# A change to a kernel

A Trainium2 kernel in Tile. Each change is traced through the code before it is run; then its result is given, and at the end why.

## The reference

~~~python
import jax, jax.numpy as jnp
from jax import lax
import numpy as np
D_MODEL = 1024
BATCH = 1
SEQ = 2048
DEPTH = 1
CHUNK = 64
N_MIXERS = 2
CONV_WIDTH = 3
N_HEADS = 16
HEAD_DIM = D_MODEL // N_HEADS
LEFT_CHUNKS = 8
BAND = (LEFT_CHUNKS + 1) * CHUNK
MAX_REL_DIST = 256
N_REL = 2 * MAX_REL_DIST + 1
D_FF = (((8 * D_MODEL + 2) // 3 + 255) // 256) * 256
N_CONV_LAYERS = (DEPTH + N_MIXERS - 1) // N_MIXERS
N_ATTN_LAYERS = DEPTH // N_MIXERS
N_ADA = 6
RMS_EPS = 1e-6
NEG_INF = -1e30
kernel_name = "hybrid_conv_chunkattn_sandwich_adaln"
def rms_norm(x, g):
    xf = x.astype(jnp.float32)
    y = xf * lax.rsqrt(jnp.mean(xf * xf, axis=-1, keepdims=True) + RMS_EPS)
    return (y * g.astype(jnp.float32)).astype(x.dtype)
def modulate(h, shift, scale):
    return h * (1.0 + scale[:, None, :]) + shift[:, None, :]
def short_conv_mixer(h, w_in, w_conv, w_out):
    d = h.shape[-1]
    bcv = h @ w_in
    gate_b, gate_c, v = jnp.split(bcv, 3, axis=-1)
    u = gate_c * v
    conv = lax.conv_general_dilated(
        u, w_conv[:, None, :].astype(u.dtype),
        window_strides=(1,), padding=[(CONV_WIDTH - 1, 0)],
        dimension_numbers=("NWC", "WIO", "NWC"), feature_group_count=d)
    return (gate_b * conv) @ w_out
def _rel_bias_index():
    qi = np.arange(CHUNK)[:, None]
    kj = np.arange(BAND)[None, :]
    dist = qi + LEFT_CHUNKS * CHUNK - kj
    return (np.clip(dist, -MAX_REL_DIST, MAX_REL_DIST) + MAX_REL_DIST).astype(np.int32)
def chunked_rel_attention(h, w_qkv, rel_bias, w_out):
    b, s, d = h.shape
    n_chunks = s // CHUNK
    qkv = (h @ w_qkv).reshape(b, s, 3, N_HEADS, HEAD_DIM)
    q = qkv[:, :, 0] * (HEAD_DIM ** -0.5)
    k = qkv[:, :, 1]
    v = qkv[:, :, 2]
    pad = ((0, 0), (LEFT_CHUNKS * CHUNK, 0), (0, 0), (0, 0))
    k_pad = jnp.pad(k, pad)
    v_pad = jnp.pad(v, pad)
    q_chunks = q.reshape(b, n_chunks, CHUNK, N_HEADS, HEAD_DIM).transpose(1, 0, 2, 3, 4)
    bias = rel_bias.astype(jnp.float32)[:, jnp.asarray(_rel_bias_index())]
    key_slot = jnp.arange(BAND)
    def one_chunk(args):
        n, qc = args
        kb = lax.dynamic_slice_in_dim(k_pad, n * CHUNK, BAND, axis=1)
        vb = lax.dynamic_slice_in_dim(v_pad, n * CHUNK, BAND, axis=1)
        scores = jnp.einsum("bqhd,bkhd->bhqk", qc, kb).astype(jnp.float32) + bias[None]
        valid = key_slot >= (LEFT_CHUNKS - n) * CHUNK
        scores = jnp.where(valid[None, None, None, :], scores, NEG_INF)
        p = jax.nn.softmax(scores, axis=-1).astype(vb.dtype)
        return jnp.einsum("bhqk,bkhd->bqhd", p, vb)
    out = lax.map(one_chunk, (jnp.arange(n_chunks, dtype=jnp.int32), q_chunks))
    out = out.transpose(1, 0, 2, 3, 4).reshape(b, s, d)
    return out @ w_out
def swiglu(h, w_gate_up, w_down):
    g, u = jnp.split(h @ w_gate_up, 2, axis=-1)
    return (jax.nn.silu(g) * u) @ w_down
def setup_inputs(seed: int = 0) -> dict:
    key = jax.random.key(seed)
    ks = jax.random.split(key, 14)
    f32 = jnp.float32
    sd = D_MODEL ** -0.5
    x = jax.random.normal(ks[0], (BATCH, SEQ, D_MODEL), f32)
    c = jax.random.normal(ks[1], (BATCH, D_MODEL), f32)
    ada_w = jax.random.normal(ks[2], (DEPTH, D_MODEL, N_ADA * D_MODEL), f32) * (0.5 * sd)
    ada_b = jax.random.normal(ks[3], (DEPTH, N_ADA * D_MODEL), f32) * 0.02
    norm_gains = 1.0 + 0.02 * jax.random.normal(ks[4], (DEPTH, 4, D_MODEL), f32)
    conv_w_in = jax.random.normal(ks[5], (N_CONV_LAYERS, D_MODEL, 3 * D_MODEL), f32) * sd
    conv_w = jax.random.normal(ks[6], (N_CONV_LAYERS, CONV_WIDTH, D_MODEL), f32) * (CONV_WIDTH ** -0.5)
    conv_w_out = jax.random.normal(ks[7], (N_CONV_LAYERS, D_MODEL, D_MODEL), f32) * sd
    attn_w_qkv = jax.random.normal(ks[8], (N_ATTN_LAYERS, D_MODEL, 3 * D_MODEL), f32) * sd
    attn_rel_bias = jax.random.normal(ks[9], (N_ATTN_LAYERS, N_HEADS, N_REL), f32) * 0.1
    attn_w_out = jax.random.normal(ks[10], (N_ATTN_LAYERS, D_MODEL, D_MODEL), f32) * sd
    ffn_w_gate_up = jax.random.normal(ks[11], (DEPTH, D_MODEL, 2 * D_FF), f32) * sd
    ffn_w_down = jax.random.normal(ks[12], (DEPTH, D_FF, D_MODEL), f32) * (D_FF ** -0.5)
    return {"x": x, "c": c, "ada_w": ada_w, "ada_b": ada_b, "norm_gains": norm_gains,
            "conv_w_in": conv_w_in, "conv_w": conv_w, "conv_w_out": conv_w_out,
            "attn_w_qkv": attn_w_qkv, "attn_rel_bias": attn_rel_bias, "attn_w_out": attn_w_out,
            "ffn_w_gate_up": ffn_w_gate_up, "ffn_w_down": ffn_w_down}
def reference(x, c, ada_w, ada_b, norm_gains, conv_w_in, conv_w, conv_w_out,
              attn_w_qkv, attn_rel_bias, attn_w_out, ffn_w_gate_up, ffn_w_down):
    c_act = jax.nn.silu(c)
    for i in range(DEPTH):
        mod = c_act @ ada_w[i] + ada_b[i]
        sh_m, sc_m, g_m, sh_f, sc_f, g_f = jnp.split(mod, N_ADA, axis=-1)
        h = modulate(rms_norm(x, norm_gains[i, 0]), sh_m, sc_m)
        j = i // N_MIXERS
        if i % N_MIXERS == 0:
            h = short_conv_mixer(h, conv_w_in[j], conv_w[j], conv_w_out[j])
        else:
            h = chunked_rel_attention(h, attn_w_qkv[j], attn_rel_bias[j], attn_w_out[j])
        x = x + g_m[:, None, :] * rms_norm(h, norm_gains[i, 1])
        h = modulate(rms_norm(x, norm_gains[i, 2]), sh_f, sc_f)
        h = swiglu(h, ffn_w_gate_up[i], ffn_w_down[i])
        x = x + g_f[:, None, :] * rms_norm(h, norm_gains[i, 3])
    return x
_drawn_inputs = setup_inputs
def setup_inputs(seed=0):
    import zlib
    import numpy as np
    out = dict(_drawn_inputs(seed))
    spreads = {}
    factors = {'norm_gains': 3.769}
    for name, (base, spread) in spreads.items():
        noise = np.random.default_rng([zlib.crc32(name.encode()), seed]).standard_normal(out[name].shape)
        drawn = base * np.exp(spread * noise) if base else spread * noise
        out[name] = __import__('jax').numpy.asarray(drawn.astype(out[name].dtype))
    for name, factor in factors.items():
        out[name] = (out[name] * factor).astype(out[name].dtype)
    return out
~~~

## The kernel

This version passes the check below. Parts that the changes do not touch are left out, as marked.

~~~python
from contextlib import ExitStack
from functools import partial
import numpy as np
import concourse.bass as bass
import concourse.tile as tile
from concourse import mybir
from concourse._compat import with_exitstack
F32 = mybir.dt.float32
F32R = mybir.dt.float32r
AF = mybir.ActivationFunctionType
ALU = mybir.AluOpType
P = 128
D = 1024
T = 2048
FF = 2816
KD = D // P
NF = FF // P
FH = NF // 2
EPS = 1e-6
CH = 512
NU = 2
KQ = FH // 2
QW = KQ * 2 * P
PARTS = ((0, 512), (512, 1024), (1024, QW))
LEAD = 3
UNSPLIT = {"P5": "c"}
EARLY = 5
# ... lines 28 to 34 stand in the diff
LEAD_TURN = ("P1", "P2", "P7", "P6", "P5", "P3", "P4")
STEP_TURN = ("P1", "P2", "P6", "P5", "P3", "P7", "P4")
INNER_TURN = ("P1", "P7", "P6", "P4", "P5", "P2", "P3")
EARLY_TURN = ("P1", "P2", "P6", "P7", "P5", "P4", "P3")
FIRST_OF = {"P1": "11", "P7": "22", "P6": "21", "P3": "12"}
SECOND_OF = {"P2": "11", "P5": "22", "P4": "21"}
LAST_OF = {"P2": "11", "P5": "22", "P4": "21", "P3": "12"}
PLAIN = {"P2": 0, "P3": 0, "P7": 1, "P4": 1}
RAW_BLOCK = {"P1": 0, "P2": 3, "P3": 2}
@with_exitstack
def hybrid_conv_layer(
    ctx: ExitStack,
    tc: tile.TileContext,
    x: bass.AP,
    xt_d: bass.AP,
    vec: bass.AP,
    eye: bass.AP,
    ada1: bass.AP,
    ada: bass.AP,
    c_row: bass.AP,
    w_in: bass.AP,
    w_out: bass.AP,
    w_gu: bass.AP,
    w_down: bass.AP,
    w_rest: bass.AP,
    out: bass.AP,
):
    nc = tc.nc
    class Engine:
        def __init__(self, engine):
            self.engine = engine
        def __getattr__(self, op):
            f = getattr(self.engine, op)
            def emit(*args, **kwargs):
                return tc.keep_in_program_order(f(*args, **kwargs))
            return emit
    V, A, PE, G, SP = map(Engine, (nc.vector, nc.scalar, nc.tensor, nc.gpsimd, nc.sync))
    const = ctx.enter_context(tc.tile_pool(name="const", bufs=1))
    bigs, pairs, raws, sb = (ctx.enter_context(tc.tile_pool(name=n, bufs=1)) for n in ("bigs", "pairs", "raws", "sb"))
    dram = ctx.enter_context(tc.tile_pool(name="dram", bufs=1, space=bass.MemoryType.DRAM))
    ps = ctx.enter_context(tc.tile_pool(name="ps", bufs=1, space=bass.MemoryType.PSUM))
    def big(name, dt=F32):
        return bigs.tile([P, 4, CH], dt, tag="big", bufs=NBIG, name=name)
    def raw(name):
        return raws.tile([P, CH], F32, tag="raw", bufs=NRAW, name=name)
    def pair(name):
        return pairs.tile([P, 2, CH], F32, tag="wp", bufs=NWP, name=name)
    def tmp(name):
        return sb.tile([P, CH + 2], F32, tag="tmp", bufs=NTMP, name=name)
    def small(n, name):
        return sb.tile([P, n], F32, tag="small", bufs=16, name=name)
    def bank(name):
        return ps.tile([P, CH], F32, tag="mm", bufs=8, name=name)
    now = [0]
    waiting = []
    def later(slots, f):
        waiting.append((now[0] + slots, len(waiting), f))
    def run(gen):
        def step():
            n = next(gen, None)
            if n is not None:
                later(n, step)
        step()
    def due():
        while True:
            ready = [w for w in waiting if w[0] <= now[0]]
            if not ready:
                return
            for w in sorted(ready, key=lambda w: w[:2]):
                waiting.remove(w)
                w[2]()
    def spare_bank():
        s = slots[min(int(now[0]), len(slots) - 1)]
        return s.ph.kind in ("in", "gu") or s.op not in ("P1", "P2")
    vt = const.tile([P, 112 + 24], F32, name="vt")[:, :112]
    A.dma_start(vt, vec)
    ident = const.tile([P, P], F32, name="ident")
    c_half = [tmp(f"c1_{h}")[:, :CH] for h in range(2)]
    for h in range(2):
        A.dma_start(c_half[h], c_row[:, h * CH : (h + 1) * CH].to_broadcast((P, CH)))
# ... lines 115 to 134 left out
    def mods_later(ms, pace):
        s2 = {(m, h): sb.tile([P, KD], F32, tag="ms", bufs=4, name=f"ms{m}_{h}") for m in ms for h in range(2)}
        for h in range(2):
# ... lines 138 to 148 left out
            yield pace
            load(1)
            yield pace
            A.activation(row, row, AF.Silu)
            load(2)
            yield pace
            for i, (m, n) in enumerate(todo):
# ... lines 156 to 158 left out
                yield pace
# ... lines 160 to 174 left out
    def root(v, name):
        q = sb.tile([P, 4], F32, tag="q", bufs=8, name=name + "q")
        G.tensor_tensor(q, v, mhalf, ALU.pow)
# ... lines 178 to 196 left out
    def spread_later(q, name, put, lag=4):
        dg = diagonal(q, name)
        yield lag
        put(spread(dg, name))
    def keep_row(q, name):
        row = scratch([CH], name + "w")
        later(8, lambda: A.dma_start(row.rearrange("(p t) -> p t", t=4), q))
# ... lines 204 to 234 left out
        v = small(4, name + "v")
        V.tensor_tensor(v, s[0], s[1], ALU.add)
        V.tensor_scalar(v, v, EPS, None, ALU.add)
        yield 1
        q = yield from root(v, name)
        yield 1
        yield from spread_later(q, name, put, 6)
    def scratch(shape, name):
        return dram.tile(shape, F32, name=name)
    ops = ("A11", "A12", "A22", "S1", "S2", "S3", "S4")
    y_d = [{o: scratch([P, 4, CH], f"y{u}{o}") for o in ops} for u in range(NU)]
    act_d = [{o: scratch([P, FH, CH], f"act{u}{o}") for o in ops} for u in range(NU)]
    z_d = [[scratch([P, KD, CH], f"z{u}{c}") for c in range(2)] for u in range(NU)]
    x1_d = [[scratch([P, KD, CH], f"x1{u}{c}") for c in range(2)] for u in range(NU)]
    inner_d = {o: {i: scratch([P, KQ, CH], f"f{o}{i}") for i in ("S1", "S2", "S3", "S4")} for o in ops}
    weights = {"in": w_in, "out": w_out, "gu": w_gu, "down": w_down}
    kept = {}
    def width(kind, grp):
        return CH
    def load_block(kind, grp, b):
        n = width(kind, grp)
        t = raw(f"{kind}{grp}b{b}")
        SP.dma_start(t[:, :n], weights[kind][grp, b][:, :n])
        return t[:, :n]
    class Blocks:
        NEEDS = {"P1": ("11",), "P2": ("21",), "P7": ("12", "22"), "P6": ("12", "22", "11+")}
        AFTER = {"P5": ("P2", "P6")}
        FROM = {"11": 0, "12": 1, "22": 2, "21": 3, "11+": 0}
        def __init__(self, kind, grp):
            self.kind, self.grp, self.b, self.split, self.summed = kind, grp, {}, {}, set()
        def load(self, op):
            for i in self.NEEDS.get(op, ()):
                if i not in self.b:
                    self.b[i] = load_block(self.kind, self.grp, self.FROM[i])
        def sum(self, op):
            b = self.b
            if op in ("P7", "P6") and "T3" not in self.summed:
                self.summed.add("T3")
                V.tensor_tensor(b["12"], b["22"], b["12"], ALU.subtract)
            if op == "P6":
                V.tensor_tensor(b["11+"], b["12"], b["11+"], ALU.add)
            if op == "P5":
                V.tensor_tensor(b["21"], b["21"], b["11+"], ALU.subtract)
                V.tensor_tensor(b["11+"], b["22"], b["11+"], ALU.subtract)
        def operand(self, op):
            return self.b[{"P1": "11", "P2": "21", "P3": "22", "P4": "21", "P5": "11+", "P6": "11+", "P7": "12"}[op]]
    class Between(Blocks):
        TURN = ("P1", "P3", "P5", "P2", "P7", "P6", "P4")
        NEEDS = {"P1": ("11",), "P3": ("22",), "P5": ("12",), "P2": ("21",)}
        AFTER = {"P5": ("P1",), "P6": ("P5",), "P4": ("P2",)}
        def sum(self, op):
            b = self.b
            if op == "P5":
                V.tensor_tensor(b["11"], b["12"], b["11"], ALU.subtract)
            elif op == "P7":
                V.tensor_tensor(b["12"], b["22"], b["12"], ALU.subtract)
            elif op == "P6":
                V.tensor_tensor(b["11"], b["22"], b["11"], ALU.subtract)
            elif op == "P4":
                V.tensor_tensor(b["21"], b["21"], b["11"], ALU.subtract)
        def operand(self, op):
            return self.b[{"P1": "11", "P3": "22", "P5": "11", "P2": "21", "P7": "12", "P6": "11", "P4": "21"}[op]]
    class Single:
        AFTER = {}
        def __init__(self, kind, grp, cols):
            self.kind, self.grp, self.cols = kind, grp, cols
        def load(self, op):
            self.t = raw(f"{self.kind}{self.grp}{op}")[:, : self.cols.stop - self.cols.start]
            if op in ("P1", "P2", "P3"):
                src = weights[self.kind][self.grp, {"P1": 0, "P2": 3, "P3": 2}[op]]
            else:
                src = kept[self.kind, self.grp, op]
            SP.dma_start(self.t, src[:, self.cols])
        def sum(self, op):
            pass
        def operand(self, op):
            return self.t
    def block_sums(pace, E, load, n, store):
        b11, b12 = load(0), load(1)
        yield pace
# ... lines 315 to 331 stand in the diff
            for op in ("P5", "P7", "P6", "P4"):
                kept[kind, grp, op] = scratch([P, CH], f"k{kind}{grp}{op}")
            store = lambda op, t, grp=grp: A.dma_start(kept[kind, grp, op], t)
            yield from block_sums(pace, G, partial(load_block, kind, grp), CH, store)
    outer_w = {op: [w_down[b, v] for v in range(4)] + [w_rest[b]] for op, b in RAW_BLOCK.items()}
    inner_w, rest_w = {}, {}
    def from_hbm(src, name):
        t = raw(name)
        SP.dma_start(t[:, : src.shape[-1]], src)
        return t
    def outer_sums(pace, E):
        for op in ("P5", "P7", "P6", "P4"):
            outer_w[op] = [scratch([P, QW], f"kdown{op}{v}") for v in range(4)] + [scratch([P, CH], f"kdown{op}r")]
        for v in range(5):
            for c0, c1 in PARTS if v < 4 else ((0, CH),):
                part = lambda t, c0=c0, c1=c1: t[:, c0:c1]
                src = [w_down[b, v] if v < 4 else w_rest[b] for b in range(4)]
                load = lambda b, src=src, part=part, v=v: from_hbm(part(src[b]), f"down{v}b{b}")
                store = lambda op, t, part=part, v=v, n=c1 - c0: A.dma_start(part(outer_w[op][v]), t[:, :n])
                yield from block_sums(pace, E, load, c1 - c0, store)
    def inner_sums(op, c0, c1, pace, E):
        src = outer_w[op]
        load = lambda v: from_hbm(src[v][:, c0:c1], f"downq{op}{v}")
        store = lambda o, t: A.dma_start(inner_w[op, o][:, c0:c1], t[:, : c1 - c0])
        yield from block_sums(pace, E, load, c1 - c0, store)
# ... lines 357 to 365 stand in the diff
            inner_w[op, o] = scratch([P, QW], f"qdown{op}{o}")
# ... lines 367 to 373 stand in the diff
            return t
        def store(i, t):
            A.dma_start(inner_d[o][i][:, m, :], t)
        x21, x22 = load(1, m), load(1, KQ + m)
        yield pace
# ... lines 379 to 395 stand in the diff
            self.op, self.i, self.part, self.split = op, i, part, {}
            self.n = 4 * P if part < 2 or i in PLAIN else 2 * P
        def load(self, _):
            op, i = self.op, self.i
            c0, c1 = PARTS[self.part]
            src = outer_w[op][RAW_BLOCK[i]] if i in RAW_BLOCK else inner_w[op, i]
            self.t = raw(f"down{op}{i}")
            SP.dma_start(self.t[:, : c1 - c0], src[:, c0:c1])
            if self.n > c1 - c0:
                rest = rest_w[op] if i == "P4" else outer_w[op][4][:, : 2 * P] if i == "P2" else outer_w[op][4][:, 2 * P :]
                SP.dma_start(self.t[:, c1 - c0 : self.n], rest)
        def sum(self, op):
            pass
        def operand(self, op):
            return self.t[:, : self.n]
    class Weight:
        def __init__(self, kind, grp, op, of, keep=False, ks=None, whole_words=False):
            self.whole_words = whole_words
            self.kind, self.grp, self.op, self.of, self.keep = kind, grp, op, of, keep
            self.key = (kind, grp, op)
            self.n = of.n if kind == "down" else CH
            if ks:
                self.n = len(ks) * P
                self.of = Single(kind, grp, slice(ks[0] * P, (ks[-1] + 1) * P))
            elif of:
                of.split[op] = self
        def whole(self):
            if self.of is None:
                self.w = pair(f"{self.kind}{self.grp}{self.op}k")
                SP.dma_start(self.w[:, :, : self.n], kept[self.key][:, :, : self.n])
        def blocks(self):
            if self.of:
                self.of.load(self.op)
        def sums(self):
            if self.of:
                for op in self.of.AFTER.get(self.op, ()):
                    advance("low", self.of.split[op].place)
                self.of.sum(self.op)
        def high(self):
            if self.of:
                self.t = self.of.operand(self.op)
                if self.whole_words:
                    return
                self.w = pair(f"{self.kind}{self.grp}{self.op}")
                A.copy(self.w[:, 0, : self.n].bitcast(F32R), self.t)
        def low(self):
            if self.of and not self.whole_words:
                w, n = self.w, self.n
                V.tensor_tensor(w[:, 1, :n].bitcast(F32R), self.t, w[:, 0, :n], ALU.subtract)
                if self.keep:
                    kept[self.key] = scratch([P, 2, CH], f"k{self.kind}{self.grp}{self.op}")
                    E, lag = (SP, 1) if self.kind == "gu" else (A, 2)
                    later(lag, lambda: E.dma_start(kept[self.key][:, :, :n], w[:, :, :n]))
    class Phase:
        def __init__(self, kind, u):
            self.kind, self.u, self.name = kind, u, f"{kind}{u}"
            self.A = {}
            if kind == "in":
                turn = ((0,), (1,), (2,), (3,)) if u == 0 else ((1,), (0, 2), (3,))
                self.groups = [(f, j) for js in turn for f in "cCb" for j in js]
            elif kind == "gu":
                self.groups = [("g", f + FH * i) for f in range(FH) for i in range(2)]
            else:
                self.groups = [("z", i) for i in range(4)]
            self.state = [Group(self, n, *g) for n, g in enumerate(self.groups)] if kind != "down" else []
    class Slot:
        def __init__(self, ph, n, op, sub=0):
            self.ph, self.n, self.op, self.sub = ph, n, op, sub
            self.g = ph.state[n]
            self.key, self.ks, subs = 0, range(4), 1
            if ph.kind == "out" and op in ("P1", "P2"):
                self.ks, subs = (range(3), range(3, 4))[sub], 2
            self.first, self.last = sub == 0, sub == subs - 1
            if ph.kind == "in":
                self.grp = 3 * self.g.i + "cCb".index(self.g.what)
            else:
                self.grp = n
    class Step:
        def __init__(self, ph, op, i, part):
            self.ph, self.op, self.i, self.part, self.n = ph, op, i, part, -1
            units = [(k, g) for k in range(KQ) for g in range(2)][4 * part : 4 * part + 4]
            if part == 2 and i in PLAIN:
                units += [(KQ, g) for g in range(2)]
            self.units = units
    def resident(ph):
        early = EARLY if ph.name == "in0" else LEAD
        s = [Slot(ph, n, op) for op in LEAD_TURN for n in range(early if op in ("P1", "P2") else LEAD)]
        for n in range(LEAD, len(ph.groups)):
# ... lines 484 to 487 left out
            s += [Slot(ph, n, "P6"), Slot(ph, n, "P7")]
            if n > LEAD:
                s.append(Slot(ph, n - 1, "P4"))
            s.append(Slot(ph, n, "P5"))
        return s + [Slot(ph, n, "P3"), Slot(ph, n, "P4")]
# ... lines 493 to 498 left out
    class Group:
# ... lines 500 to 519 left out
        def after(self, op):
# ... lines 521 to 526 left out
            elif op == "P6":
                self.c21 = self.dst("21")
                A.copy(self.c21, self.pa)
            elif op == "P5":
                self.c22 = self.dst("22")
                A.copy(self.c22, self.pa)
            elif op == "P4":
# ... lines 534 to 538 left out
            if op in ("P5", "P7") and {"P5", "P7"} <= self.done:
# ... lines 540 to 559 left out
        def taps(self, u, j, pos):
# ... lines 561 to 568 left out
            lag = 2.5 if self.n < LEAD else 1.5
            later(lag, lambda: A.activation(t, u[:, 2:], AF.Copy, scale=w(2)))
            later(lag + (0.5 if self.n < LEAD else 1), rest)
        def ready_b(self, c):
            if self.n < LEAD:
                later(3, partial(self.gated, c))
            else:
                self.gated(c)
        def gated(self, c):
# ... lines 578 to 588 left out
            if c == "12":
                for op, pos in ("A11", 0), ("A12", 2):
                    if own:
                        later(0.5, partial(own[op][0], t[:, pos, :]))
                        later(1, partial(own[op][1], t[:, pos, :]))
                    else:
                        later(1, partial(store_operands, y_d[ph.u], self.i, (op, t[:, pos, :])))
            self.done.add("gated" + c)
            if {"gated12", "gated21"} <= self.done:
                run(sums(t, y_d[ph.u], self.i, f"{self.name}s", own))
        def ready_g(self, c):
            if c in ("11", "21"):
                t = self.c11 if c == "11" else self.c21
                later(2 if c == "11" else 1.5, lambda: A.activation(t, t, AF.Silu))
            elif c == "12":
                V.tensor_tensor(self.act(0), self.pa, self.c11, ALU.mult)
            if c == "21":
                later(2.5, self.last_g)
        def last_g(self):
            ph, k = self.ph, self.i % FH
            V.tensor_tensor(self.act(1), self.c21, self.c22, ALU.mult)
            if self.i >= FH:
                place = k if k == FH - 1 else k // 2 + KQ * (k % 2)
                later(1, partial(store_operands, act_d[ph.u], place, ("A11", ph.y[k][:, 0, :]), ("A12", ph.y[k][:, 2, :])))
                run(sums(ph.y[k], act_d[ph.u], place, f"{self.name}s"))
# ... lines 614 to 624 left out
    def add_square(acc, key, z, name, E=G, lag=1, in_turn=True):
# ... lines 626 to 633 left out
        else:
            sq = tmp(name)
            square(sq)
            later(lag, lambda: E.tensor_tensor(acc[key][:, :CH], acc[key][:, :CH], sq[:, :CH], ALU.add))
# ... lines 638 to 641 left out
    def sums(t, d, k, name, own=None):
        s1, s2, s4 = (tmp(f"{name}{i}")[:, :CH] for i in (1, 2, 4))
        store = partial(store_operands, d, k)
        yield 1
        V.tensor_tensor(s1, t[:, 1, :], t[:, 3, :], ALU.add)
        later(3 if own else 0, partial(store, ("A22", t[:, 3, :])))
        yield 1
        V.tensor_tensor(s2, s1, t[:, 0, :], ALU.subtract)
        G.tensor_tensor(t[:, 1, :], t[:, 0, :], t[:, 1, :], ALU.subtract)
        if own:
            own["S1"][0](s1)
            later(2, partial(own["S1"][1], s1))
        else:
            store(("S1", s1))
        yield 1
        G.tensor_tensor(s4, t[:, 2, :], s2, ALU.subtract)
        if own:
            own["S2"][0](s2)
            later(1, partial(own["S2"][1], s2))
        else:
            store(("S2", s2))
        yield 1
        store(("S3", t[:, 1, :]))
        yield 1
        store(("S4", s4))
# ... lines 667 to 678 left out
    class Features:
# ... lines 680 to 697 left out
        SOURCE = {"A11": "a", "A12": "b", "S3": "e", "S2": "a", "S1": "c", "S4": "b", "A22": "d"}
# ... lines 699 to 712 left out
        def s3(self):
            self.t["e"] = big(f"{self.ph.name}e")
            self.upper("S3", less=("a", "c"))
# ... lines 716 to 719 left out
    def normalized(f, at, early):
        for op, off, step in (
# ... lines 722 to 728 left out
            ("P7", -11, partial(f.load, "c")), ("P7", -8, partial(f.scale, "c")), ("P7", -7, partial(f.shift, "c")),
            ("P7", -6, f.s3), ("P7", -5, partial(f.lower, "S3", (0, 1))), ("P7", -4, partial(f.lower, "S3", (2, 3))),
            ("P6", -12, partial(f.load, "d")), ("P6", -7, partial(f.scale, "d")), ("P6", -6, partial(f.shift, "d")),
            ("P6", -5, f.s1), ("P6", -4, partial(f.upper, "S2", less=("c", "a"))),
            ("P6", -4, partial(f.lower, "S2", (0, 1))), ("P6", -3, partial(f.lower, "S2", (2, 3))),
            ("P5", -6, partial(f.high, "S1")), ("P5", -5, partial(f.low, "S1")),
            ("P3", -8, f.s4), ("P3", -6, partial(f.high, "S4")), ("P3", -5, partial(f.low, "S4")),
            ("P4", -7, partial(f.high, "A22")), ("P4", -6, partial(f.low, "A22")),
        ):
            at(op, off - early, step)
    def loaded(ph, slots, first):
        d = y_d[ph.u]
        tiles = {}
        for n, s in enumerate(slots):
            if s.n == 0:
                op = FEATURES[s.op]
# ... lines 745 to 761 left out
                if op in ("A11", "A12", "S1", "S2"):
                    if s.sub == 0:
# ... lines 764 to 774 left out
                        ahead = 8 if op in ("S1", "S2") else 6
                        schedule(first + n - ahead, partial(load, k=k))
                        schedule(first + n - ahead + 3, partial(upper, k))
                        schedule(first + n - ahead + 4, partial(lower, k=k))
                    continue
                schedule(first + n - 6, load)
                schedule(first + n - 4, upper)
                schedule(first + n - 3, lower)
    def streamed(ph, steps, first):
        tiles, of = [], {}
        ph.at = of
        for n, s in enumerate(steps):
            for k, g in s.units:
                if g == 0 and k < KQ:
                    tiles.append((n, s.op, s.i, k))
            if s.units[-1][0] == KQ and (s.op, "rest", PLAIN[s.i]) not in of:
                rest(ph, s.op, PLAIN[s.i], first + n)
        for j in range(0, len(tiles), 4):
# ... lines 793 to 796 left out
            def load(four=four, t=t, j=j):
                t[0] = big(f"down0x{j}")
                x = 0
                while x < len(four):
                    _, op, i, k = four[x]
                    m = sum(four[y][1:3] == (op, i) for y in range(x, len(four)))
                    o = FEATURES[op]
                    if i in ("P1", "P2", "P4"):
                        src = act_d[i == "P4"][o][:, (0 if i == "P1" else KQ) + k :][:, :m, :]
                    else:
                        src = inner_d[o][FEATURES[i]][:, k : k + m, :]
# ... lines 808 to 816 left out
            sums = any(op == "P1" and i in ("P5", "P6", "P7") and k == KQ - 1 for _, op, i, k in four)
            ready = 4 if sums else -X_LOAD
            schedule(first + max(n - X_LOAD, ready), load)
            schedule(first + max(n - X_HIGH, ready + 1), upper)
            schedule(first + max(n - X_LOW, ready + 2), lower)
    def rest(ph, op, u, at):
        t = {}
        ph.at[op, "rest", u] = t, 0
        def load():
# ... lines 826 to 828 left out
            SP.dma_start(t[0], act_d[u][FEATURES[op]][:, FH - 1 :, :])
# ... lines 830 to 835 left out
        schedule(at - 6, load)
        schedule(at - 4, upper)
        schedule(at - 3, lower)
# ... lines 839 to 852 left out
    def schedule(slot, f):
        events.setdefault(max(slot, 0), []).append(f)
# ... lines 855 to 901 left out
    def after_out(ph, tok):
# ... lines 903 to 920 left out
        for k in range(KD):
# ... lines 922 to 926 left out
            later(2, partial(add_square, acc, 0, xt, f"nq{u}{tok}{k}"))
            later(3, partial(A.dma_start, x1_d[u][tok][:, k, :], xt))
# ... lines 929 to 932 left out
    def after_down(ph, u, tok):
# ... lines 934 to 953 left out
        for k in range(KD):
# ... lines 955 to 959 left out
            later(0.5 if tok else 1, partial(A.dma_start, out_tile(u, tok, k), xt))
# ... lines 961 to 971 left out
    def last_half(ph):
# ... lines 973 to 994 left out
        for k in LAST_TURN:
# ... lines 996 to 1001 left out
            else:
                (G if k in ON_POOL else V).tensor_tensor(xt, xt, z, ALU.add)
# ... lines 1004 to 1010 left out
    def inner_products(ph):
# ... lines 1012 to 1019 left out
        def done(u, tok, k):
# ... lines 1021 to 1028 left out
            else:
                add_square(ph.acc, (u, tok), t, f"down0q{u}{tok}{k}", V if tok and k < 4 else G, 0.5 if tok else 1, not tok)
                if (u, tok) == LAST:
                    later(1, scaled_z)
                    if n == KD - 1:
                        later(1.5, partial(all_but_one, ph))
            if n == KD:
                run(after_down(ph, u, tok))
        def evict(op, i, g):
# ... lines 1038 to 1040 left out
            to, base = {"P1": ("U", None), "P2": ("C11", "U"), "P6": ("U", "U"), "P5": ("C22", "U"),
                        "P3": ("C12", "C22"), "P4": ("U", "U"), "P7": ("U", "U")}[op]
            dst = tile_of(to, u, n)
            if op == "P7" and u:
# ... lines 1045 to 1055 left out
            else:
                V.tensor_tensor(dst, t, tile_of(base, u, n) if base and i in FIRST_OF else dst, ALU.add)
                if op == "P7":
                    c22 = tile_of("C22", u, n)
                    V.tensor_tensor(c22, t, c22, ALU.add)
            if LAST_OF.get(i) == c and op in ("P2", "P3", "P7", "P4"):
                tok, up = {"P2": (0, 0), "P3": (0, 1), "P7": (1, 1), "P4": (1, 0)}[op]
                done(u, tok, n + 4 * up)
        def product(s, only=None):
            op, i = s.op, s.i
            kind = {"P2": "pb", "P7": "pd", "P4": "pd"}.get(i, "pa")
            if (op, i) not in ph.bank:
                if i in ("P1", "P2", "P7"):
                    ph.bank[op, kind] = [bank(f"down0P{op}{kind}_{g}") for g in range(2)]
                ph.bank[op, i] = ph.bank[op, kind]
            final = (KQ if i in PLAIN else KQ - 1)
            for x, (k, g) in enumerate(s.units):
# ... lines 1073 to 1075 left out
                t, j = ph.at[op, i, k] if k < KQ else ph.at[op, "rest", PLAIN[i]]
# ... lines 1077 to 1079 left out
                PE.matmul(acc, wh, hi, start=k == 0 and i in ("P1", "P2", "P7"), stop=False, skip_group_check=True)
# ... lines 1081 to 1085 left out
    for ph in phases:
# ... lines 1087 to 1095 left out
        def tile_ready(tok, n, zt, ph=ph):
            later(1, partial(SP.dma_start, z_d[ph.u][tok][:, n, :], zt))
        def half_ready(tok, ph=ph):
            run(after_out(ph, tok))
# ... lines 1100 to 1102 left out
    def start():
# ... lines 1104 to 1291 left out
        follow(5, range(1))
        advance("low", 8)
        follow(6, range(1))
        products(7, range(4), range(1))
        for k in range(4):
            shift("c", k)
        advance("low", 9)
        products(8, range(4), range(1))
        follow(7, range(1))
        products(9, range(4), range(1))
        f.t["e"] = big(f"{ph.name}e")
        def e(k):
            V.tensor_tensor(f.t["e"][:, k, :], f.t["a"][:, k, :], f.t["c"][:, k, :], ALU.subtract)
            upper("S3", k)
        e(0)
        advance("high", 10)
        e(1)
        follow(8, range(1))
        advance("low", 10)
        lower("S3", 0)
        advance("high", 11)
        advance("low", 11)
        follow(9, range(1))
        lower("S3", 1)
        e(2)
        advance("high", 12)
        e(3)
        advance("low", 12)
        lower("S3", 2)
        lower("S3", 3)
        products(10, range(2))
        products(10, range(2, 4))
        passed(10)
        for k in range(4):
            mult("d", k)
            shift("d", k)
        advance("sums", 15)
        advance("high", 15)
        for k in range(4):
            V.tensor_tensor(f.t["a"][:, k, :], f.t["d"][:, k, :], f.t["e"][:, k, :], ALU.subtract)
            upper("S2", k)
            if k:
                advance("low", 12 + k)
                lower("S2", k - 1)
        lower("S2", 3)
        follow(10)
        ph.whole = {op: f.t[key] for op, key in UNSPLIT.items()}
        for k in range(4):
            V.tensor_tensor(f.t["c"][:, k, :], f.t["c"][:, k, :], f.t["d"][:, k, :], ALU.add)
            if k:
                advance("sums", 15 + k)
        advance("high", 18)
        f.s4()
        for i, step in ((15, partial(f.high, "S4")), (16, partial(f.low, "S4")),
                        (17, partial(f.high, "A22")), (18, partial(f.low, "A22")),
                        (22, partial(f.high, "S1")), (23, partial(f.low, "S1"))):
            schedule(i, step)
    for ph in phases[1:]:
        f = first[ph.name]
        if ph.kind in ("out", "down"):
            (loaded if ph.kind == "out" else streamed)(ph, own[ph.name], f)
            continue
        turn = {}
        for i, s in enumerate(slots):
            if s.ph is ph and s.n == 0 and s.op not in turn:
                turn[s.op] = i
        def at(op, off, fn, turn=turn):
            schedule(turn[op] + off, fn)
        if ph.kind == "in":
            rb_in = {}
            for tok in range(2):
                g = ph.u * 2 + tok
                schedule(f - 69 + 26 * tok, lambda g=g, tok=tok: run(norm_of_rows(g, f"r{g}", partial(put, rb_in, tok))))
            normalized(Features(ph, from_xt(ph.u), rb_in, 0), at, 0)
        else:
            rb = {}
            src = lambda t, tok, kk, u=ph.u: SP.dma_start(t, x1_d[u][tok][:, kk * 4 : kk * 4 + 4, :])
            for tok, op in ((0, "P1"), (1, "P7")):
                go = lambda u=ph.u, tok=tok, rb=rb: run(repeat_later(rb1[u, tok], f"h{u}{tok}", partial(put, rb, tok)))
                at(op, -18 - 2 * ph.u, go)
# ... lines 1372 to 1383 stand in the diff
    schedule(gu1 + 4, lambda: run(mods_later((5,), 1.25)))
    schedule(len(slots) - 2, lambda: before_last(phases[-1]))
    def multiply(s, ks=None, follow=True):
        g, op = s.g, s.op
        ks = ks or s.ks
        if s.first and op in ("P1", "P2", "P7") and ks[0] == 0:
            t = bank(f"{s.ph.name}{op}_{s.n}")
            setattr(g, {"P1": "pa", "P2": "pb", "P7": "pd"}[op], t)
        acc = {"P2": "pb", "P7": "pd", "P4": "pd"}.get(op, "pa")
        acc = getattr(g, acc)
        if s.w.whole_words:
            for k in ks:
                PE.matmul(acc, s.w.t[:, k * P : (k + 1) * P], s.ph.whole[op][:, k, :], start=False,
                          stop=k == s.ks[-1], skip_group_check=True)
            if follow:
                g.after(op)
            return
        hi, lo = s.ph.A[FEATURES[op], s.key]
        begin = s.first and op in ("P1", "P2", "P7")
        last = s.last and ks[-1] == s.ks[-1]
        for k in ks:
            c = slice((k - s.ks[0]) * P, (k - s.ks[0] + 1) * P)
            wh, wl = s.w.w[:, 0, c].bitcast(F32R), s.w.w[:, 1, c].bitcast(F32R)
            PE.matmul(acc, wh, hi[:, k, :], start=begin and k == 0, stop=False, skip_group_check=True)
            PE.matmul(acc, wl, hi[:, k, :], start=False, stop=False, skip_group_check=True)
            PE.matmul(acc, wh, lo[:, k, :], start=False, stop=last and k == ks[-1], skip_group_check=True)
        if last and follow:
            g.after(op)
    start()
    for i, s in enumerate(slots):
        if i < 3 * LEAD + 2 * (EARLY - LEAD):
            continue
        now[0] = i
        supply(i)
        for f in events.pop(i, []):
            f()
        due()
        if i >= len(slots) - 3:
            a, b, c = slots[-3:]
            for x, g in (((a, 0), (b, 0)), ((c, 0), (a, 1)), ((b, 1), (c, 1)))[i - len(slots) + 3]:
                s.ph.product(x, g)
        elif s.ph.last:
            s.ph.product(s)
        else:
            multiply(s)
        now[0] = i + 0.5
        due()
    while waiting:
        now[0] += 1
        due()
def kernel(x, c, ada_w, ada_b, norm_gains, conv_w_in, conv_w, conv_w_out,
           attn_w_qkv, attn_rel_bias, attn_w_out, ffn_w_gate_up, ffn_w_down):
    import concourse.bacc as bacc
    from concourse.bass_utils import run_bass_kernel_spmd
    cont = np.ascontiguousarray
    asn = np.asarray
    def blocks(w, pairs):
        w = asn(w)
        half = w.shape[0] // 2
        r = np.zeros((len(pairs), 4, P, CH), np.float32)
        for n, (c1, c2) in enumerate(pairs):
            for b, (h, c) in enumerate(((0, c1), (0, c2), (1, c2), (1, c1))):
                t = w[h * half : (h + 1) * half, c * P : (c + 1) * P]
                r[n, b] = t.reshape(4, P, P).transpose(1, 0, 2).reshape(P, CH)
        return r
    QUADS = ((0, 0), (0, 1), (1, 1), (1, 0))
    wd = asn(ffn_w_down)[0].reshape(2, FH, P, 2, 4, P)
    quads, rest = np.zeros((4, 4, P, QW), np.float32), np.zeros((4, P, CH), np.float32)
    for b, (h, up) in enumerate(QUADS):
        for v, (kh, gh) in enumerate(QUADS):
            t = wd[h, kh : 2 * KQ : 2, :, up, 2 * gh : 2 * gh + 2, :]
            quads[b, v] = t.transpose(1, 0, 2, 3).reshape(P, QW)
        rest[b] = wd[h, FH - 1, :, up].reshape(P, CH)
    aw = asn(ada_w)[0]
    in_pairs = [p for j in range(4) for p in ((8 + j, 16 + j), (12 + j, 20 + j), (j, 4 + j))]
    gu_pairs = [(f + FH * i, NF + f + FH * i) for f in range(FH) for i in range(2)]
    arrays = {
        "x_d": cont(asn(x)[0]),
        "xt_d": cont(asn(x)[0].reshape(T // CH, CH, 2, 4, P).transpose(0, 2, 4, 3, 1)).reshape(T // CH, 2, P, 4 * CH),
        "vec_d": cont(np.concatenate([
# ... lines 1464 to 1483 left out
~~~

## The check

Each version is built for the chip and then run in the instruction-level simulator with its race detector on. The run must end, and the outputs must be finite and agree with the reference within bounds. A version can fail by a data race, a semaphore race, a deadlock, NaN or inf, wrong values, a read of memory that it has not written, or a refusal by the build. The simulator fills memory that was never written with NaN and refuses most reads of bytes that still belong to an earlier tile. Tile gives a tile its slot at its first write; tiles of one tag take their slots in the order in which the code first writes them, while other ready work may be reordered; a deadlock over slots is found when the kernel is built. The race detector takes semaphore waits and drains, with what follows from them, as order. Queue order serves between TensorE's matmuls and transposes, except in the row-tile case below; on another engine it does not order a compute instruction's write after an earlier compute instruction's read, whatever the distance. It also counts as data races, when nothing orders them, two engines on one PSUM bank and 32-partition quadrant, reads included; two matmuls from different row tiles of one tiling mode into one bank and quadrant; and two Pool instructions in which different Q7 cores both read or both write the same 16 partitions, the cores being counted from each operand's start partition. A wait on an engine's compute instruction covers its earlier compute instructions. Most reads of SBUF or PSUM bytes last written under another tensor's name are refused, padding included.

## Change 1, to the kernel above

~~~diff
--- before.py
+++ after.py
@@ -28,7 +28,8 @@
 WHOLE, BLOCKS, SUMS, HIGH, LOW = 5, 9, 7, 5, 4
 X_LOAD, X_HIGH, X_LOW = 6, 4, 3
 GU1_EARLY = 0
-INNER_AT, INNER_EVERY = (20, 40, 150, 170, 60, 190, 210), 6
+INNER_AT = (8, 74, 89, 104, 119, 162, 186)
+INNER_EVERY = (9, 5, 5, 5, 5, 8, 8)
 NBIG, NWP, NRAW, NTMP, NRB = 17, 7, 16, 10, 2
 VB, VG, VW, VC = 0, 48, 80, 104
 FEATURES = {"P1": "A11", "P2": "A12", "P3": "S4", "P4": "A22", "P5": "S1", "P6": "S2", "P7": "S3"}
@@ -315,17 +316,17 @@
         b22 = load(2)
         yield pace
         E.tensor_tensor(b11[:, :n], b12[:, :n], b11[:, :n], ALU.subtract)
-        later(3, partial(store, "P5", b11))
+        later(2, partial(store, "P5", b11))
         b21 = load(3)
         yield pace
         E.tensor_tensor(b12[:, :n], b22[:, :n], b12[:, :n], ALU.subtract)
-        later(3, partial(store, "P7", b12))
+        later(2, partial(store, "P7", b12))
         yield pace
         E.tensor_tensor(b22[:, :n], b22[:, :n], b11[:, :n], ALU.subtract)
-        later(3, partial(store, "P6", b22))
+        later(2, partial(store, "P6", b22))
         yield pace
         E.tensor_tensor(b21[:, :n], b21[:, :n], b22[:, :n], ALU.subtract)
-        later(3, partial(store, "P4", b21))
+        later(2, partial(store, "P4", b21))
         yield pace
     def sums_later(kind, grps, pace):
         for grp in grps:
@@ -357,9 +358,9 @@
     def inner_rest(op, E):
         t = from_hbm(outer_w[op][4], f"downr{op}")
         rest_w[op] = scratch([P, 2 * P], f"rdown{op}")
-        yield 3
+        yield 2
         E.tensor_tensor(t[:, : 2 * P], t[:, : 2 * P], t[:, 2 * P :], ALU.subtract)
-        yield 3
+        yield 2
         A.dma_start(rest_w[op], t[:, : 2 * P])
     def all_inner_sums(op, first, every, pace, E):
         for o in ("P5", "P7", "P6", "P4"):
@@ -367,7 +368,7 @@
         for n, (c0, c1) in enumerate(PARTS):
             schedule(first + n * every, lambda c0=c0, c1=c1: run(inner_sums(op, c0, c1, pace, E)))
         schedule(first + len(PARTS) * every - 1, lambda: run(inner_rest(op, E)))
-    def feature_sums(o, m, pace, E):
+    def feature_sums(o, m, pace, lag, E):
         def load(u, k):
             t = raw(f"x{o}{u}{k}")
             SP.dma_start(t, act_d[u][o][:, k, :])
@@ -379,17 +380,17 @@
         x11 = load(0, m)
         yield pace
         E.tensor_tensor(x22, x21, x22, ALU.add)
-        later(3, partial(store, "S1", x22))
+        later(lag, partial(store, "S1", x22))
         x12 = load(0, KQ + m)
         yield pace
         E.tensor_tensor(x21, x11, x21, ALU.subtract)
-        later(3, partial(store, "S3", x21))
+        later(lag, partial(store, "S3", x21))
         yield pace
         E.tensor_tensor(x11, x22, x11, ALU.subtract)
-        later(3, partial(store, "S2", x11))
+        later(lag, partial(store, "S2", x11))
         yield pace
         E.tensor_tensor(x12, x12, x11, ALU.subtract)
-        later(3, partial(store, "S4", x12))
+        later(lag, partial(store, "S4", x12))
     class Piece:
         AFTER = {}
         def __init__(self, op, i, part):
@@ -1372,12 +1373,13 @@
             normalized(Features(ph, src, rb, 1), at, GU1_EARLY * ph.u)
     schedule(24, lambda: run(sums_later("out", range(4), 2)))
     gu0, gu1, down = (first[n] for n in ("gu0", "gu1", "down0"))
-    schedule(gu0 + 64, lambda: run(outer_sums(1.0, G)))
+    schedule(gu0 + 4, lambda: run(outer_sums(1.1, V)))
     for n, op in enumerate(STEP_TURN):
-        all_inner_sums(op, gu0 + INNER_AT[n], INNER_EVERY, 1.5, V)
+        all_inner_sums(op, gu0 + INNER_AT[n], INNER_EVERY[n], 1.25, V)
     for m in range(KQ):
         for n, op in enumerate(STEP_TURN):
-            schedule(gu1 + 28 * (m + 1) + 10 + 4 * n, lambda op=op, m=m: run(feature_sums(FEATURES[op], m, 1.0, V)))
+            at = (28 * (m + 1) + 10 + 4 * n, 1.0, 3) if m < KQ - 1 else (149 + 10 * n, 1.0, 3) if n else (149, 0.7, 1.5)
+            schedule(gu1 + at[0], lambda op=op, m=m, at=at: run(feature_sums(FEATURES[op], m, *at[1:], V)))
     schedule(first["out0"] - 2, lambda: run(mods_later((3,), 1.25)))
     schedule(first["out0"] - 23, lambda: run(mods_later((2,), 1.0)))
     schedule(first["in1"] + 60, lambda: run(mods_later((4,), 1.25)))
~~~

### Trace

**1. Hunks, in diff order.**
- `INNER_AT`/`INNER_EVERY`: start slots of the inner weight sums per op, and now a step per op.
- `block_sums`: the lag from sum to store goes from 3 to 2 slots; "raw" tiles and the DRAM scratch of `kept`, `outer_w`, `inner_w` are touched.
- `inner_rest`: two yields of 3 become 2; touches `rest_w` and `outer_w[op][4]`.
- `feature_sums`: takes `lag`; touches raw tiles, `act_d`, `inner_d`.
- Schedules: `outer_sums` moves from gu0+64, pace 1.0, on G to gu0+4, pace 1.1, on V. The inner pace goes from 1.5 to 1.25. The last feature row goes to gu1+149+10n.

No PSUM bank or explicit semaphore is altered.

**2. Which clock do the generators run on?** `run` calls `later(n, step)`, which stores `now[0] + slots`. The main loop sets `now[0] = i`, calls `due()`, then sets `now[0] = i + 0.5` and calls `due()` again. `due` picks `w[0] <= now[0]` and does not move `now[0]` to the due time. So every yield is rounded up to half a slot, and the next is counted from the rounded time. Pace 1.1 from 4 is due at 5.1, runs at 5.5, is next due at 6.6 and runs at 7.0. The effective pace is 1.5. Pace 1.25 is also 1.5, and 0.7 is 1.0.

**3. Length of the moved `outer_sums`.** `block_sums` has six yields: after loads 0 and 1, after load 2, after load 3, after P7, after P6 and after P4. One block takes 6 × 1.5 = 9 slots. There are 4 × 3 blocks for v = 0..3 and one for v = 4, thirteen in all. Counting from gu0, block n starts at 4 + 9n.
- First, n=0 (v=0, columns 0:512): starts at 4. The P5 sum is at 7 and stored at 9; P7 at 8.5 and 10.5; P6 at 10 and 12; P4 at 11.5 and 13.5.
- Middle, n=6 (v=2, first part): starts at 58, P6 stored at 66.
- n=9 (v=3, 0:512): starts at 85, P6 sum at 91, P6 store at 93.
- n=10 and n=11: start at 94 and 103, P6 stores at 102 and 111.
- Last, n=12 (v=4): starts at 112, P5 store at 117, P6 store at 120.

**4. Are these bytes there when the inner sums read them?** The readers follow `STEP_TURN = ("P1", "P2", "P6", "P5", "P3", "P7", "P4")`. P1, P2 and P3 read `w_down` and `w_rest`, which are inputs, so their starts at 8, 74 and 119 depend on no scratch.

P6 is at 89 with step 5. `inner_sums` takes `src = outer_w[op]`; the list exists since slot 4, so the lookup itself succeeds. Part 0 issues `load(0)` and `load(1)` at 89, `load(2)` at 90.5 and `load(3)` at 92. The last is `SP.dma_start(t[:, : src.shape[-1]], src)` from `outer_w["P6"][3][:, 0:512]`. Its only writer is the n=9 store, issued at 93, after the read. The tile `kdownP63` has no write at all before that.

**5. Is that one tight case or several?** P6 part 1 starts at 94 and reads v=3 at 97; the writer comes at 102. Part 2 starts at 99 and reads v=3 at 102; the writer comes at 111. `inner_rest` runs at 89 + 15 − 1 = 103 and reads `outer_w["P6"][4]`; the writer comes at 120. The rest read is early by 17 slots, so rounding at one point does not decide it.

Even a block that took exactly 6.6 slots would only put the v=4 P6 store near 4 + 79.2 + 4.4 + 2 = 89.6. With that ideal timing all reads would be in time, and the half-slot rounding is what removes the margin. Step 2's loop lines fix the rounding.

**6. Can Tile move the write ahead of the read?** Dependencies come from the order in which code traces accesses. A later store is a write after that read, not its producer. The `Engine` wrapper also keeps each engine's instructions in program order. So no wait makes the read see the sum, and the read meets bytes that nothing wrote.

**7. The other non-raw ops.** P5 at 104 reads v=3 of part 0 at 107 (P5 store at 85 + 5 = 90), of part 1 at 112 (99) and of part 2 at 117 (108). Its rest is at 118, and the v=4 P5 store is at 117, so this holds by one slot. P7 at 162 and P4 at 186 come after 121.5, when the last P4 store is issued. Only P6 is short.

**8. Shorter store lags.** The sum on E precedes the store on A by two slots in trace order, and the store reads the same raw tile that the sum wrote. Later sums read `b11` and `b22` without writing them again before the store, as in `b22 - b11` and `b21 - b22`. The content is right. `inner_rest` likewise loads at y, sums at y+2 and stores at y+4, in order.

**9. Moved G to V.** `E.tensor_tensor(...)` takes SBUF fp32 operands of equal start partition, which is legal on the Vector engine. The Trainium skill's VectorE page warns about two SBUF inputs in different quadrants; all of these start at partition 0.

**10. Last feature row.** For m=4, A11 of k=9 is read at gu1+149. Group 19's P4 falls at slot 145 if the four unseen lines of `resident` hold P1, P2 and P3, which the total of 154 slots supports, and gu0's last two slots follow gu1's first two. `last_g` then follows at about 147.5 and the A11 store at 148.5, before 149. Delays inside `after` are left out, so the exact margin is not confirmed. The S4 feature store at 155.5 precedes the earliest streamed read at 154 + 4.

**11. Raw slots.** More generators overlap in gu0 with 16 raw buffers. Each tile's last use follows within a few slots in trace order; the unseen weight supply prevents a full count, so no finding rests on it.

**12. Weighing.** The P6 inner sums read `kdownP63`, and later `kdownP6r`, before any store to them is traced. This is certain on every schedule, because it follows from trace order. Never-written memory is filled with NaN and the read is itself a failure, so the forecast is a read of unwritten scratch, ahead of any NaN further on. The builder might instead object to reading a tile before its first write, which is less likely.

Verdict before the run: it reads memory that it has not written, or goes out of bounds (chance of passing: 6 in 100).

### Result

The version produced NaN or inf.

~~~text
NonfiniteError: kdownP63_6159 has 65536 nan elements, 100%
~~~

## Trying a fix

Steps 4 and 5 found this: kdownP63 is outer_w["P6"][3], and 65536 elements are 128 × 512, the part 0 read. A repair must put every P6 read after its store; exchanging the start slots of P6 and P3 does, since P3 reads inputs.

~~~diff
--- before.py
+++ after.py
@@ -29,5 +29,5 @@
 X_LOAD, X_HIGH, X_LOW = 6, 4, 3
 GU1_EARLY = 0
-INNER_AT = (8, 74, 89, 104, 119, 162, 186)
+INNER_AT = (8, 74, 119, 104, 89, 162, 186)
 INNER_EVERY = (9, 5, 5, 5, 5, 8, 8)
 NBIG, NWP, NRAW, NTMP, NRB = 17, 7, 16, 10, 2
~~~

P6 now reads v=3 at 122, 127 and 132, after stores at 93, 102 and 111; its rest read at 133 follows the store at 120. P5's rest still holds, 118 against 117. P3 and P6 share step 5 and tile counts, so the raw slot load keeps its pattern, and both finish well before the down phase. The remaining risk is a second fault that the NaN hid, likely around the last feature row. Chance of passing: 85 in 100.

The patched version passed the check.

The run confirms that the exchange lets every P6 load follow its store, and no second fault showed; the patched version was not run on a chip. This cures the fault and keeps the moved outer sums, paces and lags. It gives up P6's early start, now 30 slots later, while P3 starts 30 earlier. Pace 1.0 in `outer_sums`, giving six-slot blocks, would be another place; by the count it would put the v=4 P6 store at 82, before the first P6 load at 89. Raw occupancy was not counted.

## Why change 1 failed

Scratch must be written earlier in traced order than it is read, because Tile takes its waits from that order. The rule follows from how the order is traced; the runs agree. Before the change `outer_sums` started at 64 with pace 1.0, so its last store fell at 144, before P6's start at 150.

A chip would be harmed too (not run): the load would take old DRAM bytes as weights.

The trace in hindsight. Steps 2 to 5 decided it: half-slot rounding, 9-slot blocks and the comparison of P6's stores with its loads. Recounted, they hold.

Step 10 is false in "the earliest streamed read at 154 + 4": the down phase starts at gu1+156, and the floor of 4 covers only groups holding P1 with P5, P6 or P7 at k = 4; others use -`X_LOAD`, so loads may start at 150. Step 12 and the verdict named the failure class wrongly, as a read of unwritten memory: the run reported that same read as NaN in the scratch.

Step 10's group timing rested on left-out lines, and step 11 left raw slots uncounted. The pass of the patched version settles neither exact margin, though it met no fault there in the simulator; it keeps the shortened lags, the move to V and the last feature row.

To carry over. When a producer generator and its readers are rescheduled by separate constants, round each pace to the slot clock and compare each load with the stores that write the bytes it reads, since Tile cannot order a read after a store traced later. Comparing whole tiles would be too strict: P5's first load from `kdownP53` is at 107 and the last store to that tile at 108, yet each part is stored before it is read.
